# A change to a kernel

A Trainium2 kernel in Tile. Each change is traced through the code before it is run; then its result is given, and at the end why.

## The inputs

From the reference program:

~~~python
D_MODEL = 1024
BATCH = 1
SEQ = 512
DEPTH = 1
D_MIX = D_MODEL
ATT_WIDTH = D_MIX // 2
SSM_WIDTH = D_MIX - ATT_WIDTH
ATT_HEAD_DIM = 64
ATT_V_DIM = 2 * ATT_HEAD_DIM
ATT_HEADS = ATT_WIDTH // ATT_V_DIM
Q_BLOCK = 128
SSM_GROUP = 16
SSM_GROUPS = SSM_WIDTH // SSM_GROUP
SSM_STATE = 64
DT_MIN = 1e-3
DT_MAX = 1e-1
D_FF = 2816
D_IN = 3 * ATT_WIDTH + SSM_WIDTH
EPS = 1e-6
kernel_name = "hybrid_diffattn_s5_macaron_layer"
~~~

The reference program's inputs, by name, type and shape:

~~~text
x: float32 [1, 512, 1024]
ff1_pre_g: float32 [1, 1024]
ff1_w_gate: float32 [1, 1024, 2816]
ff1_w_up: float32 [1, 1024, 2816]
ff1_w_down: float32 [1, 2816, 1024]
ff1_post_g: float32 [1, 1024]
mix_pre_g: float32 [1, 1024]
w_in: float32 [1, 1024, 2048]
lambda_q1: float32 [1, 64]
lambda_k1: float32 [1, 64]
lambda_q2: float32 [1, 64]
lambda_k2: float32 [1, 64]
attn_subln_g: float32 [1, 128]
ssm_a_re: float32 [1, 32, 64]
ssm_a_im: float32 [1, 32, 64]
ssm_log_dt: float32 [1, 32]
ssm_b_re: float32 [1, 32, 64, 16]
ssm_b_im: float32 [1, 32, 64, 16]
ssm_c_re: float32 [1, 32, 16, 64]
ssm_c_im: float32 [1, 32, 16, 64]
ssm_d: float32 [1, 512]
ssm_w_glu: float32 [1, 512, 512]
ssm_b_glu: float32 [1, 512]
ssm_norm_g: float32 [1, 512]
w_out: float32 [1, 1024, 1024]
mix_post_g: float32 [1, 1024]
ff2_pre_g: float32 [1, 1024]
ff2_w_gate: float32 [1, 1024, 2816]
ff2_w_up: float32 [1, 1024, 2816]
ff2_w_down: float32 [1, 2816, 1024]
ff2_post_g: float32 [1, 1024]
~~~

## The kernel

This version passes the check below.

~~~python
from contextlib import ExitStack
import concourse.bass as bass
import concourse.tile as tile
from concourse import mybir
from concourse.masks import make_causal_mask, make_identity
from concourse._compat import with_exitstack
F32 = mybir.dt.float32
F32R = mybir.dt.float32r
BF16 = mybir.dt.bfloat16
I32 = mybir.dt.int32
AF = mybir.ActivationFunctionType
ALU = mybir.AluOpType
AX = mybir.AxisListType
P = 128
SEQ, DM, FF = 512, 1024, 2816
NT = SEQ // P
KD = DM // P
NF = FF // P
HEADS, HD, VD = 4, 64, 128
GROUPS, STATE, CH = 32, 64, 16
SW = GROUPS * CH
GP = GROUPS // 2
TC = 8
NC = SEQ // TC
EPS = 1e-6
LAM_INIT = 0.2
MASK = -1e30
STEPS = 3
PSLOTS = 8
@with_exitstack
def hybrid_layer(
    ctx: ExitStack,
    tc: tile.TileContext,
    x, ff1_pre_g, ff1_w_gate, ff1_w_up, ff1_w_down, ff1_post_g,
    mix_pre_g, w_in, lambda_q1, lambda_k1, lambda_q2, lambda_k2, attn_subln_g,
    ssm_a_re, ssm_a_im, ssm_log_dt, ssm_b_re, ssm_b_im, ssm_c_re, ssm_c_im,
    ssm_d, ssm_w_glu, ssm_b_glu, ssm_norm_g, w_out, mix_post_g,
    ff2_pre_g, ff2_w_gate, ff2_w_up, ff2_w_down, ff2_post_g,
    out,
):
    nc = tc.nc
    act, dve, pool, pe, sp = nc.scalar, nc.vector, nc.gpsimd, nc.tensor, nc.sync
    const = ctx.enter_context(tc.tile_pool(name="const", bufs=1))
    ring = ctx.enter_context(tc.tile_pool(name="ring", bufs=4))
    heap = ctx.enter_context(tc.tile_pool(name="heap", bufs=15))
    gains = ctx.enter_context(tc.tile_pool(name="gains", bufs=2))
    tmp = ctx.enter_context(tc.tile_pool(name="tmp", bufs=6))
    small = ctx.enter_context(tc.tile_pool(name="small", bufs=1))
    psum = ctx.enter_context(tc.tile_pool(name="psum", bufs=4, space=bass.MemoryType.PSUM))
    dram = ctx.enter_context(tc.tile_pool(name="dram", bufs=1, space=bass.MemoryType.DRAM))
    def page(shape, dtype=F32, name="page"):
        return heap.tile(shape, dtype, tag="page", name=name)
    def scratch(shape, dtype=F32, name="scratch"):
        return tmp.tile(shape, dtype, tag="scratch", name=name)
    def tiny(n, name="tiny", bufs=None, dtype=F32):
        return small.tile([P, n], dtype, tag=f"{name}{n}", name=name, bufs=bufs)
    def bank(tag="m", name="bank"):
        return psum.tile([P, 512], F32, tag=tag, name=name)
    ident = const.tile([P, P], F32, name="ident")
    make_identity(nc, ident)
    identb = const.tile([P, P], BF16, name="identb")
    pool.tensor_copy(identb, ident)
    cmask = const.tile([P, P], BF16, name="cmask")
    make_causal_mask(nc, cmask, MASK)
    mhalf = const.tile([P, 1], F32, name="mhalf")
    pool.memset(mhalf, -0.5)
    x_sb = [const.tile([P, DM], F32, name=f"x{t}") for t in range(NT)]
    for t in range(NT):
        act.dma_start(out=x_sb[t], in_=x[0, t * P:(t + 1) * P, :])
    def gain_row(g, n, name):
        tl = gains.tile([P, n], F32, tag="gain", name=name)
        pool.dma_start(out=tl, in_=g[0:1, 0:n].broadcast_to([P, n]))
        return tl
    def split(raw, wh, wl):
        act.copy(wh, raw)
        dve.tensor_tensor(wl, raw, wh.bitcast(F32), ALU.subtract)
    def weights(src, shape):
        raw = ring.tile(shape, F32, tag="raw", name="raw", bufs=3)
        sp.dma_start(out=raw, in_=src)
        wh = ring.tile(shape, F32R, tag="wh", name="wh")
        wl = ring.tile(shape, F32R, tag="wl", name="wl")
        split(raw, wh, wl)
        return wh, wl
    def mm3(ps, a, b, start, stop):
        pe.matmul(ps, a[0], b[0], start=start, stop=False)
        pe.matmul(ps, a[0], b[1], start=False, stop=False)
        pe.matmul(ps, a[1], b[0], start=False, stop=stop)
    def rsqrt_of(parts, eps):
        r = tiny(1, "rinv", bufs=8)
        if len(parts) == 2:
            s = tiny(1, "ssum", bufs=8)
            pool.tensor_tensor(s, parts[0], parts[1], ALU.add)
        else:
            s = parts[0]
        pool.tensor_scalar(r, s, eps, None, ALU.add)
        pool.tensor_tensor(r, r, mhalf, ALU.pow)
        return r
    def sum_sq(src, scale):
        junk = scratch(list(src.shape), BF16, "junk")
        s = tiny(1, "ss", bufs=12)
        act.activation(junk, src, AF.Square, scale=scale, accum_out=s)
        return s
    class Normed:
        def __init__(self, gain):
            self.g = gain_row(gain, DM, "pre_g")
            self.hi = [page([P, 4, SEQ], F32R, "xn_hi") for _ in range(2)]
            self.lo = [page([P, 4, SEQ], F32R, "xn_lo") for _ in range(2)]
        def tile(self, t):
            xt = x_sb[t]
            ss = [sum_sq(xt[:, h * 512:(h + 1) * 512], 1.0 / 32) for h in range(2)]
            r = rsqrt_of(ss, EPS)
            for h in range(2):
                xs = scratch([P, 512], F32, "xs")
                cs = slice(h * 512, (h + 1) * 512)
                dve.scalar_tensor_tensor(xs, xt[:, cs], r, self.g[:, cs], ALU.mult, ALU.mult)
                ps = bank(name="ps_xn")
                for k in range(4):
                    pe.transpose(ps[:, k * P:(k + 1) * P], xs[:, k * P:(k + 1) * P], ident)
                pv = ps.rearrange("p (k t) -> p k t", k=4)
                hi = self.hi[h][:, :, t * P:(t + 1) * P]
                act.copy(hi, pv)
                dve.tensor_tensor(self.lo[h][:, :, t * P:(t + 1) * P], pv, hi.bitcast(F32), ALU.subtract)
        def get(self, k, a=0, b=SEQ):
            return self.hi[k // 4][:, k % 4, a:b], self.lo[k // 4][:, k % 4, a:b]
    def col_weights(w, c0):
        return weights(w[0, :, c0:c0 + P].rearrange("(k p) c -> p k c", p=P), [P, KD, P])
    def col_mm(ps, w, xn, a, b):
        for k in range(KD):
            mm3(ps[:, a:b], (w[0][:, k, :], w[1][:, k, :]), xn.get(k, a, b), k == 0, k == KD - 1)
    def row_products(lhs, w, nf, c0, last, done, hooks={}):
        acc = [bank("acc", "acc") for _ in range(NT)]
        units = {}
        def rhs(f):
            if f // 2 not in units:
                src = w[0, (f // 2) * 256:(f // 2) * 256 + 256, c0:c0 + 512]
                units[f // 2] = weights(src.rearrange("(f p) c -> p f c", p=P), [P, 2, 512])
            u = units[f // 2]
            return u[0][:, f % 2, :], u[1][:, f % 2, :]
        def step(f, t):
            hi, lo = lhs(f)
            ts = slice(t * P, (t + 1) * P)
            mm3(acc[t], (hi[:, ts], lo[:, ts]), rhs(f), f == 0, f == nf - 1)
        for f in range(nf - last):
            for t in range(NT):
                step(f, t)
            if f in hooks:
                hooks[f]()
        for t in range(NT):
            for f in range(nf - last, nf):
                step(f, t)
            done(t, acc[t])
    def out_block(lhs, w, nf, last, gain, half, finished, hooks={}):
        g = gain_row(gain, DM, "post_g")
        keep = page([P, NT, 512], F32, "half0")
        ss0 = {}
        sc, eps = (1.0 / 16, 4 * EPS) if half else (1.0 / 32, EPS)
        def done0(t, ps):
            ss0[t] = sum_sq(ps, sc)
            dve.tensor_tensor(keep[:, t, :], ps, g[:, 0:512], ALU.mult)
        def done1(t, ps):
            ss1 = sum_sq(ps, sc)
            r = rsqrt_of([ss0[t], ss1], eps)
            h1 = scratch([P, 512], F32, "h1")
            dve.tensor_tensor(h1, ps, g[:, 512:1024], ALU.mult)
            dve.scalar_tensor_tensor(x_sb[t][:, 0:512], keep[:, t, :], r, x_sb[t][:, 0:512], ALU.mult, ALU.add)
            dve.scalar_tensor_tensor(x_sb[t][:, 512:1024], h1, r, x_sb[t][:, 512:1024], ALU.mult, ALU.add)
            finished(t)
        row_products(lhs, w, nf, 0, last, done0)
        row_products(lhs, w, nf, 512, last, done1, hooks)
    def gate_up(xn, w_gate, w_up, tick=None):
        h = {}
        def finish(f, ps_g, ps_u):
            if f % 2 == 0:
                h[f // 2] = page([P, 2, 2, SEQ], F32R, "h")
            sg = scratch([P, SEQ], F32, "sg")
            act.activation(sg, ps_g, AF.Silu)
            hf = scratch([P, SEQ], F32, "hf")
            dve.tensor_tensor(hf, sg, ps_u, ALU.mult)
            hi, lo = h[f // 2][:, f % 2, 0, :], h[f // 2][:, f % 2, 1, :]
            act.copy(hi, hf)
            dve.tensor_tensor(lo, hf, hi.bitcast(F32), ALU.subtract)
        lead = 2
        first = []
        for f in range(lead):
            for w in (w_gate, w_up):
                first.append((bank("acc", "ps_gu"), col_weights(w, f * P)))
        for a, b in ((0, 256), (256, 512)):
            for ps, wu in first:
                col_mm(ps, wu, xn, a, b)
        for f in range(lead):
            finish(f, first[2 * f][0], first[2 * f + 1][0])
        for f in range(lead, NF):
            pair = []
            for w in (w_gate, w_up):
                ps = bank("acc", "ps_gu")
                col_mm(ps, col_weights(w, f * P), xn, 0, SEQ)
                pair.append(ps)
                if tick:
                    tick()
            finish(f, *pair)
        return lambda f: (h[f // 2][:, f % 2, 0, :], h[f // 2][:, f % 2, 1, :])
    def horner(z, coefs, n, name):
        acc = tiny(n, name)
        dve.tensor_scalar(acc, z, coefs[0], coefs[1], ALU.mult, ALU.add)
        for c in coefs[2:]:
            dve.tensor_tensor(acc, acc, z, ALU.mult)
            dve.tensor_scalar(acc, acc, c, None, ALU.add)
        return acc
    MAGIC = 12582912.0
    def round_to_int(z, scale, n):
        k = tiny(n, "rk")
        dve.tensor_scalar(k, z, scale, None, ALU.mult)
        dve.tensor_scalar(k, k, MAGIC, None, ALU.add)
        dve.tensor_scalar(k, k, MAGIC, None, ALU.subtract)
        return k
    def reduced(z, k, parts, n):
        r = tiny(n, "rr")
        src = z
        for c in parts:
            dve.scalar_tensor_tensor(r, k, -c, src, ALU.mult, ALU.add)
            src = r
        return r
    def exp_rows(o, z, n):
        y = tiny(n, "ey")
        dve.tensor_scalar(y, z, 175.0, -174.0, ALU.min, ALU.max)
        dve.tensor_scalar(y, y, 0.5, None, ALU.mult)
        k = round_to_int(y, 1.4426950408889634, n)
        r = reduced(y, k, (0.693359375, -2.12194440e-4), n)
        p = horner(r, (1.9875691500e-4, 1.3981999507e-3, 8.3334519073e-3, 4.1665795894e-2,
                       1.6666665459e-1, 5.0000001201e-1), n, "ep")
        dve.tensor_tensor(p, p, r, ALU.mult)
        dve.tensor_tensor(p, p, r, ALU.mult)
        dve.tensor_tensor(p, p, r, ALU.add)
        dve.tensor_scalar(p, p, 1.0, None, ALU.add)
        ki = tiny(n, "eki", dtype=I32)
        dve.tensor_scalar(k, k, 127.0, None, ALU.add)
        dve.tensor_copy(ki, k)
        dve.tensor_single_scalar(ki, ki, 23, ALU.logical_shift_left)
        dve.tensor_tensor(p, p, ki.bitcast(F32), ALU.mult)
        dve.tensor_tensor(o, p, p, ALU.mult)
    def sincos_rows(s_out, c_out, z, n):
        k = round_to_int(z, 0.6366197723675814, n)
        r = reduced(z, k, (1.5703125, 4.837512969970703125e-4, 7.5497899548918821e-8), n)
        z2 = tiny(n, "z2")
        dve.tensor_tensor(z2, r, r, ALU.mult)
        s = horner(z2, (-1.9515295891e-4, 8.3321608736e-3, -1.6666654611e-1), n, "sp")
        dve.tensor_tensor(s, s, z2, ALU.mult)
        dve.tensor_tensor(s, s, r, ALU.mult)
        dve.tensor_tensor(s, s, r, ALU.add)
        c = horner(z2, (2.443315711809948e-5, -1.388731625493765e-3, 4.166664568298827e-2), n, "cp")
        dve.tensor_tensor(c, c, z2, ALU.mult)
        dve.tensor_scalar(c, c, -0.5, None, ALU.add)
        dve.tensor_tensor(c, c, z2, ALU.mult)
        dve.tensor_scalar(c, c, 1.0, None, ALU.add)
        ki = tiny(n, "ski", bufs=2, dtype=I32)
        dve.tensor_copy(ki, k)
        kn = tiny(n, "ski", bufs=2, dtype=I32)
        dve.tensor_single_scalar(kn, ki, 1, ALU.add)
        def bits(src, b, scale, add):
            m = tiny(n, "skm", bufs=1, dtype=I32)
            dve.tensor_single_scalar(m, src, b, ALU.bitwise_and)
            f = tiny(n, "skf", bufs=4)
            dve.tensor_copy(f, m)
            dve.tensor_scalar(f, f, scale, add, ALU.mult, ALU.add)
            return f
        odd = bits(ki, 1, 1.0, 0.0)
        even = bits(ki, 1, -1.0, 1.0)
        ssign = bits(ki, 2, -1.0, 1.0)
        csign = bits(kn, 2, -1.0, 1.0)
        for dst, a, b, sg in ((s_out, s, c, ssign), (c_out, c, s, csign)):
            t1 = tiny(n, "st", bufs=2)
            t2 = tiny(n, "st", bufs=2)
            dve.tensor_tensor(t1, a, even, ALU.mult)
            dve.tensor_tensor(t2, b, odd, ALU.mult)
            dve.tensor_tensor(t1, t1, t2, ALU.add)
            dve.tensor_tensor(dst, t1, sg, ALU.mult)
    def cmul_rows(o, a, b):
        t = tiny(2 * GP, "cm_t").rearrange("p (r g) -> p r g", r=2)
        u = tiny(2 * GP, "cm_u").rearrange("p (r g) -> p r g", r=2)
        dve.tensor_tensor(t, a, b[:, 0:1, :].broadcast_to([P, 2, GP]), ALU.mult)
        dve.tensor_tensor(u, a, b[:, 1:2, :].broadcast_to([P, 2, GP]), ALU.mult)
        dve.tensor_tensor(o[:, 0, :], t[:, 0, :], u[:, 1, :], ALU.subtract)
        dve.tensor_tensor(o[:, 1, :], t[:, 1, :], u[:, 0, :], ALU.add)
    def cmul_wide(o_re, o_im, a_re, a_im, f, g0, ng, inner):
        fr = f[:, 0, g0:g0 + ng].unsqueeze(2).broadcast_to([P, ng, inner])
        fi = f[:, 1, g0:g0 + ng].unsqueeze(2).broadcast_to([P, ng, inner])
        t = [pslot([P, ng, inner], F32, "cw") for _ in range(2)]
        dve.tensor_tensor(t[0], a_re, fr, ALU.mult)
        pool.tensor_tensor(t[1], a_im, fi, ALU.mult)
        dve.tensor_tensor(o_re, t[0], t[1], ALU.subtract)
        t = [pslot([P, ng, inner], F32, "cw") for _ in range(2)]
        dve.tensor_tensor(t[0], a_re, fi, ALU.mult)
        pool.tensor_tensor(t[1], a_im, fr, ALU.mult)
        dve.tensor_tensor(o_im, t[0], t[1], ALU.add)
    class Ssm:
        pass
    S = Ssm()
    slots = []
    def pslot(shape, dtype=F32, name=""):
        if not slots:
            for _ in range(PSLOTS // 4):
                pg = page([P, 4, 512], F32, "pslots")
                slots.extend(pg[:, j, :] for j in range(4))
        sl = slots[len(slots) and pslot.n % len(slots)]
        pslot.n += 1
        n = 1
        for d in shape[1:]:
            n *= d
        sl = sl[0:shape[0], 0:n]
        if len(shape) == 3:
            sl = sl.rearrange("p (a b) -> p a b", a=shape[1])
        if len(shape) == 4:
            sl = sl.rearrange("p (a b c) -> p a b c", a=shape[1], b=shape[2])
        return sl
    pslot.n = 0
    def ssm_small():
        rows = pslot([GP, 3, P], F32, "ssm_rows")
        sp.dma_start(out=rows[:, 0, :], in_=ssm_a_re[0].rearrange("(g two) p -> g (two p)", two=2))
        sp.dma_start(out=rows[:, 1, :], in_=ssm_a_im[0].rearrange("(g two) p -> g (two p)", two=2))
        ldt = const.tile([GP, 2], F32, name="ldt")
        sp.dma_start(out=ldt, in_=ssm_log_dt[0].rearrange("(g two) -> g two", two=2))
        dve.tensor_copy(rows[:, 2, :].rearrange("g (two p) -> g two p", two=2),
                        ldt.unsqueeze(2).broadcast_to([GP, 2, STATE]))
        lamv = pslot([P, 4, HD], F32, "lamv")
        for i, v in enumerate((lambda_q1, lambda_k1, lambda_q2, lambda_k2)):
            pool.dma_start(out=lamv[:, i, :], in_=v[0:1, :].broadcast_to([P, HD]))
        ps = bank(name="ps_par")
        for i in range(3):
            pe.transpose(ps[:, i * GP:(i + 1) * GP], rows[:, i, :], ident[0:GP, 0:GP])
        yield
        lam = const.tile([P, 2, GP], F32, name="lam")
        dve.tensor_copy(lam, ps[:, 0:2 * GP].rearrange("p (r g) -> p r g", r=2))
        args = const.tile([P, GP + 2], F32, name="exp_args")
        dve.tensor_copy(args[:, 0:GP], ps[:, 2 * GP:3 * GP])
        lp = pslot([P, 2, HD], F32, "lamp")
        dve.tensor_tensor(lp, lamv[:, 0:4:2, :], lamv[:, 1:4:2, :], ALU.mult)
        dve.tensor_reduce(args[:, GP:GP + 2], lp, AX.X, ALU.add)
        ex = const.tile([P, GP + 2], F32, name="exp_vals")
        yield
        exp_rows(ex, args, GP + 2)
        yield
        dt = ex[:, 0:GP]
        S.coef = const.tile([P, 2], F32, name="coef")
        pool.memset(S.coef[:, 0:1], 1.0)
        dve.tensor_tensor(S.coef[:, 1:2], ex[:, GP + 1:GP + 2], ex[:, GP:GP + 1], ALU.subtract)
        dve.tensor_scalar(S.coef[:, 1:2], S.coef[:, 1:2], -LAM_INIT, None, ALU.add)
        zr, zi = tiny(GP, "zr"), tiny(GP, "zi")
        dve.tensor_tensor(zr, lam[:, 0, :], dt, ALU.mult)
        dve.tensor_tensor(zi, lam[:, 1, :], dt, ALU.mult)
        mag = const.tile([P, GP], F32, name="mag")
        exp_rows(mag, zr, GP)
        yield
        ph = [const.tile([P, 2, GP], F32, name=f"phase{i}") for i in range(10)]
        sincos_rows(ph[0][:, 1, :], ph[0][:, 0, :], zi, GP)
        yield
        a = [const.tile([P, 2, GP], F32, name=f"a{i}") for i in range(3)]
        dve.tensor_tensor(a[0], ph[0], mag.unsqueeze(1).broadcast_to([P, 2, GP]), ALU.mult)
        for i in range(2):
            cmul_rows(a[i + 1], a[i], a[i])
        for i in range(9):
            cmul_rows(ph[i + 1], ph[i], ph[i])
        yield
        r8 = const.tile([P, GP], F32, name="r8")
        dve.tensor_tensor(r8, mag, mag, ALU.mult)
        dve.tensor_tensor(r8, r8, r8, ALU.mult)
        dve.tensor_tensor(r8, r8, r8, ALU.mult)
        den = tiny(GP, "den")
        d2 = tiny(GP, "d2")
        dve.tensor_tensor(den, lam[:, 0, :], lam[:, 0, :], ALU.mult)
        dve.tensor_tensor(d2, lam[:, 1, :], lam[:, 1, :], ALU.mult)
        dve.tensor_tensor(den, den, d2, ALU.add)
        dve.reciprocal(den, den)
        num = const.tile([P, 2, GP], F32, name="num")
        dve.tensor_copy(num, a[0])
        dve.tensor_scalar(num[:, 0, :], num[:, 0, :], -1.0, None, ALU.add)
        cl = const.tile([P, 2, GP], F32, name="conj_lam")
        dve.tensor_tensor(cl, lam, den.unsqueeze(1).broadcast_to([P, 2, GP]), ALU.mult)
        dve.tensor_scalar(cl[:, 1, :], cl[:, 1, :], -1.0, None, ALU.mult)
        fac = const.tile([P, 2, GP], F32, name="bfac")
        cmul_rows(fac, num, cl)
        yield
        S.a, S.ph, S.r8, S.fac = a, ph, r8, fac
        drow = pslot([GROUPS, CH], F32, "drow")
        sp.dma_start(out=drow, in_=ssm_d[0].rearrange("(g h) -> g h", h=CH))
        psd = bank(name="ps_d")
        pe.transpose(psd[0:CH, 0:GROUPS], drow, ident[0:GROUPS, 0:GROUPS])
        dcol = const.tile([CH, GROUPS], F32, name="dcol")
        dve.tensor_copy(dcol, psd[0:CH, 0:GROUPS])
        S.dcol = dcol
    def ssm_tables():
        cs = page([P, 2, GP, NC], F32, "phases")
        pool.memset(cs[:, 0, :, 0:1], 1.0)
        pool.memset(cs[:, 1, :, 0:1], 0.0)
        n = 1
        i = 3
        while n < NC:
            for g0 in range(0, GP, 8):
                gs = slice(g0, g0 + 8)
                cmul_wide(cs[:, 0, gs, n:2 * n], cs[:, 1, gs, n:2 * n],
                          cs[:, 0, gs, 0:n], cs[:, 1, gs, 0:n], S.ph[i], g0, 8, n)
                yield
            n *= 2
            i += 1
        S.cs_d = dram.tile([P, 2 * GP * NC], F32, name="cs_d")
        S.im_d = dram.tile([P, 4, 1024], F32, name="im_d")
        S.om_d = dram.tile([P, 4, 1024], F32, name="om_d")
        sp.dma_start(out=S.cs_d, in_=cs.rearrange("p r g c -> p (r g c)"))
        bt = pslot([P, 2, GP, CH], F32, "bt")
        sp.dma_start(out=bt[:, 0], in_=ssm_b_re[0].rearrange("(g two) p h -> (two p) g h", two=2))
        sp.dma_start(out=bt[:, 1], in_=ssm_b_im[0].rearrange("(g two) p h -> (two p) g h", two=2))
        prep = page([P, 4, 512], F32, "prep")
        bb = prep[:, 0, :].rearrange("p (r g h) -> p r g h", r=2, g=GP)
        c0 = prep[:, 1, :].rearrange("p (r g h) -> p r g h", r=2, g=GP)
        b2 = prep[:, 2, :].rearrange("p (g h) -> p g h", h=CH)
        c2 = prep[:, 3, :].rearrange("p (g h) -> p g h", h=CH)
        cmul_wide(bb[:, 0], bb[:, 1], bt[:, 0], bt[:, 1], S.fac, 0, GP, CH)
        yield
        for ri, c in enumerate((ssm_c_re, ssm_c_im)):
            ct = pslot([P, 4, 2, STATE], F32, "ct")
            for dup in range(2):
                sp.dma_start(out=ct[:, :, dup, :], in_=c[0].rearrange("(q g) h p -> (g h) q p", q=4))
            psc = bank(name="ps_c")
            for q in range(4):
                pe.transpose(psc[:, q * P:(q + 1) * P], ct[:, q].rearrange("p d s -> p (d s)"), ident)
            pv = psc.rearrange("p (g two h) -> p two g h", two=2, h=CH)
            for two in range(2):
                rows = slice(two * 64, two * 64 + 64)
                dve.tensor_copy(c0[rows, ri], pv[rows, two])
            yield
        for two in range(2):
            rows = slice(two * 64, two * 64 + 64)
            dve.tensor_copy(b2[0:64, two::2, :], bb[rows, 0])
            dve.tensor_copy(b2[64:128, two::2, :], bb[rows, 1])
            dve.tensor_copy(c2[0:64, two::2, :], c0[rows, 0])
            dve.tensor_scalar(c2[64:128, two::2, :], c0[rows, 1], -1.0, None, ALU.mult)
        S.prep = (bb, b2, c0, c2)
        S.kd = kd = dram.tile([CH, GROUPS, 112 + P], F32, name="kd")
        zt = pslot([CH, 112], F32, "zt")
        pool.memset(zt, 0.0)
        for q in range(4):
            sp.dma_start(out=kd[:, q * 8:q * 8 + 8, 0:112], in_=zt.unsqueeze(1).broadcast_to([CH, 8, 112]))
    def ssm_maps(blk):
        if True:
            bb, b2, c0, c2 = S.prep
            kd = S.kd
            g0 = blk * 4
            itca = page([P, 2, 2, 4, TC, CH], F32, "itca")
            it = itca[:, 0]
            dve.tensor_copy(it[:, :, :, 7, :], bb[:, :, g0:g0 + 4, :])
            m, i = 1, 0
            while m < TC:
                iv = it.rearrange("p r g t h -> p r g (t h)")
                src = slice((TC - m) * CH, TC * CH)
                dst = slice((TC - 2 * m) * CH, (TC - m) * CH)
                cmul_wide(iv[:, 0, :, dst], iv[:, 1, :, dst], iv[:, 0, :, src], iv[:, 1, :, src],
                          S.a[i], g0, 4, m * CH)
                yield
                m *= 2
                i += 1
            imom = page([P, 2, 1024], F32, "imom")
            imv = imom[:, 0, :].rearrange("p (r g s) -> p r g s", r=2, g=4)
            for ri in range(2):
                ps = bank(name="ps_it")
                for g in range(4):
                    pe.transpose(ps[:, g * P:(g + 1) * P], it[:, ri, g].rearrange("p t h -> p (t h)"), ident)
                act.copy(imv[:, ri], ps.rearrange("p (g s) -> p g s", g=4))
                yield
            ca = itca[:, 1]
            cv = ca.rearrange("p r g t h -> p r g (t h)")
            cmul_wide(ca[:, 0, :, 0, :], ca[:, 1, :, 0, :], c0[:, 0, g0:g0 + 4, :], c0[:, 1, g0:g0 + 4, :],
                      S.a[0], g0, 4, CH)
            yield
            m, i = 1, 0
            while m < TC:
                src = slice(0, m * CH)
                dst = slice(m * CH, 2 * m * CH)
                cmul_wide(cv[:, 0, :, dst], cv[:, 1, :, dst], cv[:, 0, :, src], cv[:, 1, :, src],
                          S.a[i], g0, 4, m * CH)
                yield
                m *= 2
                i += 1
            om = imom[:, 1, :].rearrange("p (g s) -> p g s", g=8)
            for two in range(2):
                rows = slice(two * 64, two * 64 + 64)
                dve.tensor_copy(om[0:64, two::2, :], cv[rows, 0])
                dve.tensor_scalar(om[64:128, two::2, :], cv[rows, 1], -1.0, None, ALU.mult)
            yield
            for q in range(2):
                ksb = pslot([CH, 4, P], F32, "ksb")
                gs = slice(blk * 8 + q * 4, blk * 8 + q * 4 + 4)
                ps = bank(name="ps_k")
                for g in range(4):
                    gg = blk * 8 + q * 4 + g
                    pe.matmul(ps[0:CH, g * P:g * P + CH], b2[:, gg, :], c2[:, gg, :],
                              start=(g == 0), stop=False, skip_group_check=True)
                    pe.matmul(ps[0:CH, g * P + CH:(g + 1) * P], b2[:, gg, :], om[:, q * 4 + g, 0:112],
                              start=False, stop=(g == 3), skip_group_check=True)
                act.copy(ksb, ps[0:CH].rearrange("p (g s) -> p g s", g=4))
                dd = pslot([CH, 4, CH], F32, "dd")
                pool.tensor_tensor(dd, S.dcol[:, gs].unsqueeze(2).broadcast_to([CH, 4, CH]),
                                   ident[0:CH, 0:CH].unsqueeze(1).broadcast_to([CH, 4, CH]), ALU.mult)
                pool.tensor_tensor(ksb[:, :, 0:CH], ksb[:, :, 0:CH], dd, ALU.add)
                sp.dma_start(out=kd[:, gs, 112:112 + P], in_=ksb)
                yield
            sp.dma_start(out=S.im_d[:, blk, :], in_=imom[:, 0, :])
            sp.dma_start(out=S.om_d[:, blk, :], in_=imom[:, 1, :])
    def ssm_parameters():
        yield from ssm_small()
        yield from ssm_tables()
        for blk in range(4):
            yield from ssm_maps(blk)
    def ssm_load_states():
        S.cs = page([P, 2, GP, NC], F32, "phases")
        sp.dma_start(out=S.cs.rearrange("p r g c -> p (r g c)"), in_=S.cs_d)
        S.im = []
        for j in range(2):
            t = page([P, 2, 1024], F32, "im")
            sp.dma_start(out=t, in_=S.im_d[:, 2 * j:2 * j + 2, :])
            S.im += [t[:, 0], t[:, 1]]
    def ssm_load_outputs():
        S.mm, S.om = [], []
        for j in range(2):
            t = page([P, 2, 1024], F32, "om")
            sp.dma_start(out=t, in_=S.om_d[:, 2 * j:2 * j + 2, :])
            S.om += [t[:, 0], t[:, 1]]
            t = page([P, 2, 1024], F32, "mm")
            tv = t.rearrange("p b (g s) -> p (b g) s", s=P)
            for tau in range(TC):
                sp.dma_start(out=tv[tau * CH:(tau + 1) * CH],
                             in_=S.kd[:, j * 16:j * 16 + 16, 112 - 16 * tau:240 - 16 * tau])
            S.mm += [t[:, 0], t[:, 1]]
    ud = dram.tile([SW, SEQ], F32, name="ud")
    def ssm_project(xn):
        units = [(bank("acc", "ps_u"), col_weights(w_in, 1536 + j * P)) for j in range(4)]
        for a, b in ((0, 256), (256, 512)):
            for ps, wu in units:
                col_mm(ps, wu, xn, a, b)
        for j, (ps, _) in enumerate(units):
            ut = scratch([P, TC, NC], F32, "ut")
            act.copy(ut, ps.rearrange("p (c t) -> p t c", t=TC))
            act.dma_start(out=ud[j * P:(j + 1) * P, :], in_=ut.rearrange("p t c -> p (t c)"))
        S.u = page([P, GROUPS, NC], F32, "u")
        for hf in range(2):
            src = ud[hf * 256:(hf + 1) * 256, :].rearrange("(g h) (t c) -> t h g c", h=CH, t=TC)
            for tau in range(TC):
                sp.dma_start(out=S.u[tau * CH:(tau + 1) * CH, hf * 16:hf * 16 + 16, :], in_=src[tau])
        S.g = page([P, 4, SW], F32, "g")
        S.x = {}
    def ssm_states(blk):
        imv = S.im[blk].rearrange("p (r g s) -> p r g s", r=2, g=4)
        ps = bank(name="ps_s")
        pv = ps.rearrange("p (r gc) -> p r gc", r=2)
        for g in range(4):
            for two in range(2):
                for ri in range(2):
                    pe.matmul(pv[two * 64:two * 64 + 64, ri, g * NC:(g + 1) * NC],
                              imv[:, ri, g, two * 64:two * 64 + 64], S.u[:, blk * 8 + g * 2 + two, :],
                              start=True, stop=True, skip_group_check=True)
        gs = slice(blk * 4, blk * 4 + 4)
        cos = S.cs[:, 0, gs, :].rearrange("p g c -> p (g c)").unsqueeze(1).broadcast_to([P, 2, 256])
        sin = S.cs[:, 1, gs, :].rearrange("p g c -> p (g c)").unsqueeze(1).broadcast_to([P, 2, 256])
        tcos = scratch([P, 2, 256], F32, "tcos")
        tsin = scratch([P, 2, 256], F32, "tsin")
        dve.tensor_tensor(tcos, pv, cos, ALU.mult)
        dve.tensor_tensor(tsin, pv, sin, ALU.mult)
        z = scratch([P, 2, 256], F32, "z")
        pool.tensor_tensor(z[:, 0], tcos[:, 0], tsin[:, 1], ALU.add)
        pool.tensor_tensor(z[:, 1], tcos[:, 1], tsin[:, 0], ALU.subtract)
        w = scratch([P, 2, 256], F32, "w")
        for ri in range(2):
            for g in range(4):
                cs = slice(g * NC, (g + 1) * NC)
                dve.tensor_tensor_scan(w[:, ri, cs], S.r8[:, blk * 4 + g:blk * 4 + g + 1].broadcast_to([P, NC]),
                                       z[:, ri, cs], 0.0, ALU.mult, ALU.add)
        wcos = scratch([P, 2, 256], F32, "wcos")
        wsin = scratch([P, 2, 256], F32, "wsin")
        dve.tensor_tensor(wcos, w, cos, ALU.mult)
        pool.tensor_tensor(wsin, w, sin, ALU.mult)
        xt = scratch([P, 8, NC], F32, "xt")
        pool.memset(xt[:, :, 0:1], 0.0)
        v = lambda tl, ri, rows: tl[rows, ri, :].rearrange("p (g c) -> p g c", g=4)[:, :, 0:NC - 1]
        for two in range(2):
            rows = slice(two * 64, two * 64 + 64)
            dve.tensor_tensor(xt[0:64, two::2, 1:NC], v(wcos, 0, rows), v(wsin, 1, rows), ALU.subtract)
            dve.tensor_tensor(xt[64:128, two::2, 1:NC], v(wcos, 1, rows), v(wsin, 0, rows), ALU.add)
        S.x[blk] = xt
    def ssm_outputs(blk):
        mm = S.mm[blk].rearrange("p (g i par h) -> p g par i h", g=8, i=4, par=2)
        om = S.om[blk].rearrange("p (g i par h) -> p g par i h", g=8, i=4, par=2)
        ps = bank(name="ps_y")
        for par in range(2):
            for g in range(8):
                o = ps[par * 64:par * 64 + 64, g * 64:(g + 1) * 64]
                pe.matmul(o, S.u[:, blk * 8 + g, :], mm[:, g, par], start=(g == 0), stop=False, skip_group_check=True)
                pe.matmul(o, S.x[blk][:, g, :], om[:, g, par], start=False, stop=(g == 7), skip_group_check=True)
        act.activation(S.g[:, :, blk * P:(blk + 1) * P].rearrange("p i (g h) -> p i g h", h=CH),
                       ps.rearrange("p (g i h) -> p i g h", g=8, i=4), AF.Gelu_apprx_tanh)
    def glu_init():
        S.wg = [weights(ssm_w_glu[0, j * 256:(j + 1) * 256, :].rearrange("(k p) c -> p k c", p=P), [P, 2, SW])
                for j in range(2)]
        S.bias = gain_row(ssm_b_glu, SW, "b_glu")
        S.ng = gain_row(ssm_norm_g, SW, "norm_g")
        S.o = [page([P, 4, SEQ], F32R, "o_ssm") for _ in range(2)]
    def glu(i):
        gi = S.g[:, i, :]
        ps = bank(name="ps_gt")
        for k in range(4):
            pe.transpose(ps[:, k * P:(k + 1) * P], gi[:, k * P:(k + 1) * P], ident)
        gh = scratch([P, 512], F32R, "gh")
        gl = scratch([P, 512], F32R, "gl")
        split(ps, gh, gl)
        pz = bank(name="ps_z")
        for k in range(4):
            ks = slice(k * P, (k + 1) * P)
            mm3(pz, (gh[:, ks], gl[:, ks]), (S.wg[k // 2][0][:, k % 2, :], S.wg[k // 2][1][:, k % 2, :]),
                k == 0, k == 3)
        zt = scratch([P, 512], F32, "zt2")
        dve.tensor_tensor(zt, pz, S.bias, ALU.add)
        th = scratch([P, 512], F32, "th")
        act.activation(th, zt, AF.Tanh, scale=0.5)
        og = scratch([P, 512], F32, "og")
        dve.scalar_tensor_tensor(og, th, 1.0, gi, ALU.add, ALU.mult)
        ss = sum_sq(og, 0.5 / (512.0 ** 0.5))
        r = rsqrt_of([ss], EPS)
        rh = tiny(1, "rh", bufs=4)
        pool.tensor_scalar(rh, r, 0.5, None, ALU.mult)
        dve.scalar_tensor_tensor(og, og, rh, S.ng, ALU.mult, ALU.mult)
        po = bank(name="ps_os")
        for k in range(4):
            pe.transpose(po[:, k * P:(k + 1) * P], og[:, k * P:(k + 1) * P], ident)
        pv = po.rearrange("p (k par c) -> p k par c", k=4, par=2)
        for par in range(2):
            hi = S.o[0][:, :, 2 * i + par::TC]
            act.copy(hi, pv[:, :, par, :])
            dve.tensor_tensor(S.o[1][:, :, 2 * i + par::TC], pv[:, :, par, :], hi.bitcast(F32), ALU.subtract)
    A = Ssm()
    def att_values(xn):
        A.v = page([P, NT, HEADS * VD], F32, "v")
        row_products(xn.get, w_in, KD, 1024, 2, lambda t, ps: act.copy(A.v[:, t, :], ps))
        A.sub = const.tile([P, VD], F32, name="subln")
        pool.dma_start(out=A.sub, in_=attn_subln_g[0:1, :].broadcast_to([P, VD]))
        dve.tensor_scalar(A.sub, A.sub, 1.0 - LAM_INIT, None, ALU.mult)
        A.o = []
    def att_project(h, xn):
        qk = page([P, 3, SEQ], F32, "qk")
        ps = bank("acc", "ps_q")
        col_mm(ps, col_weights(w_in, h * P), xn, 0, SEQ)
        pool.memset(qk[64:128, 0, :], 0.0)
        pool.memset(qk[0:64, 1, :], 0.0)
        act.mul(qk[0:64, 0, :], ps[0:64], HD ** -0.5)
        act.mul(qk[64:128, 1, :], ps[64:128], HD ** -0.5)
        ps = bank("acc", "ps_k2")
        col_mm(ps, col_weights(w_in, 512 + h * P), xn, 0, SEQ)
        act.copy(qk[:, 2, :], ps)
        return qk
    def attend(h, qk):
        if h % 2 == 0:
            A.o.append(page([P, 2, 2, SEQ], F32R, "o_att"))
        po = bank("acc", "ps_o")
        for i in range(NT):
            n = (i + 1) * P
            pr, ssum = [], tiny(2, "psum", bufs=4)
            for c in range(2):
                ps = bank(name="ps_sc")
                pe.matmul(ps[:, 0:n], qk[:, c, i * P:(i + 1) * P], qk[:, 2, 0:n], start=True, stop=False)
                pe.matmul(ps[:, i * P:n], identb, cmask, start=False, stop=True)
                mx = tiny(1, "mx", bufs=8)
                dve.tensor_reduce(mx, ps[:, 0:n], AX.X, ALU.max, negate=True)
                p = scratch([P, SEQ], F32, "p")
                act.activation(p[:, 0:n], ps[:, 0:n], AF.Exp, bias=mx, accum_out=ssum[:, c:c + 1])
                pr.append(p)
            rc = tiny(2, "rc", bufs=4)
            dve.reciprocal(rc, ssum)
            dve.tensor_tensor(rc, rc, S.coef, ALU.mult)
            dve.tensor_scalar(pr[0][:, 0:n], pr[0][:, 0:n], rc[:, 0:1], None, ALU.mult)
            dve.scalar_tensor_tensor(pr[0][:, 0:n], pr[1][:, 0:n], rc[:, 1:2], pr[0][:, 0:n], ALU.mult, ALU.add)
            pt = bank(name="ps_at")
            for kb in range(i + 1):
                pe.transpose(pt[:, kb * P:(kb + 1) * P], pr[0][:, kb * P:(kb + 1) * P], ident)
            at = scratch([P, SEQ], F32, "at")
            act.copy(at[:, 0:n], pt[:, 0:n])
            os = slice(i * VD, (i + 1) * VD)
            for kb in range(i + 1):
                pe.matmul(po[:, os], at[:, kb * P:(kb + 1) * P], A.v[:, kb, h * VD:(h + 1) * VD],
                          start=(kb == 0), stop=(kb == i), skip_group_check=True)
            ss = sum_sq(po[:, os], 1.0 / (VD ** 0.5))
            r = rsqrt_of([ss], EPS)
            on = scratch([P, VD], F32, "on")
            dve.scalar_tensor_tensor(on, po[:, os], r, A.sub, ALU.mult, ALU.mult)
            pq = bank(name="ps_ot")
            pe.transpose(pq[:, 0:P], on, ident)
            hi = A.o[h // 2][:, h % 2, 0, i * P:(i + 1) * P]
            act.copy(hi, pq[:, 0:P])
            dve.tensor_tensor(A.o[h // 2][:, h % 2, 1, i * P:(i + 1) * P], pq[:, 0:P], hi.bitcast(F32), ALU.subtract)
    xn = Normed(ff1_pre_g)
    for t in range(NT):
        xn.tile(t)
    background = ssm_parameters()
    def tick():
        for _ in range(STEPS):
            next(background, None)
    lhs = gate_up(xn, ff1_w_gate, ff1_w_up, tick)
    for _ in background:
        pass
    def next_norm(gain):
        box = {}
        def fin(t):
            if "n" not in box:
                box["n"] = Normed(gain)
            box["n"].tile(t)
        return box, fin
    box, fin = next_norm(mix_pre_g)
    out_block(lhs, ff1_w_down, NF, 6, ff1_post_g, True, fin, {1: ssm_load_states, 13: ssm_load_outputs})
    xn = box["n"]
    ssm_project(xn)
    for b in range(4):
        ssm_states(b)
    att_values(xn)
    for b in range(4):
        ssm_outputs(b)
    qk = {0: att_project(0, xn)}
    glu_init()
    for i in range(4):
        glu(i)
    qk[1] = att_project(1, xn)
    attend(0, qk[0])
    qk[2] = att_project(2, xn)
    attend(1, qk[1])
    qk[3] = att_project(3, xn)
    attend(2, qk[2])
    attend(3, qk[3])
    def mixed(f):
        if f < 4:
            return S.o[0][:, f, :], S.o[1][:, f, :]
        f -= 4
        return A.o[f // 2][:, f % 2, 0, :], A.o[f // 2][:, f % 2, 1, :]
    class WOut:
        def __getitem__(self, idx):
            b, rows, cols = idx
            r0 = (rows.start + 512) % 1024
            return w_out[b, r0:r0 + 256, cols]
    box, fin = next_norm(ff2_pre_g)
    out_block(mixed, WOut(), 8, 4, mix_post_g, False, fin)
    xn = box["n"]
    lhs = gate_up(xn, ff2_w_gate, ff2_w_up)
    def store(t):
        act.dma_start(out=out[0, t * P:(t + 1) * P, :], in_=x_sb[t])
    out_block(lhs, ff2_w_down, NF, 6, ff2_post_g, True, store)
_INS = [
    "x", "ff1_pre_g", "ff1_w_gate", "ff1_w_up", "ff1_w_down", "ff1_post_g",
    "mix_pre_g", "w_in", "lambda_q1", "lambda_k1", "lambda_q2", "lambda_k2", "attn_subln_g",
    "ssm_a_re", "ssm_a_im", "ssm_log_dt", "ssm_b_re", "ssm_b_im", "ssm_c_re", "ssm_c_im",
    "ssm_d", "ssm_w_glu", "ssm_b_glu", "ssm_norm_g", "w_out", "mix_post_g",
    "ff2_pre_g", "ff2_w_gate", "ff2_w_up", "ff2_w_down", "ff2_post_g",
]
_OUTS = [((1, 512, 1024), "float32")]
def kernel(**inputs):
    import numpy as _np
    import concourse.bacc as _bacc
    import concourse.tile as _tile
    from concourse import mybir as _mybir
    from concourse.bass_utils import run_bass_kernel_spmd as _run
    nc = _bacc.Bacc("TRN2", target_bir_lowering=False, num_devices=1)
    arrays, args = {}, []
    for name in _INS:
        a = _np.ascontiguousarray(inputs[name])
        arrays[f"in_{name}_dram"] = a
        args.append(nc.dram_tensor(f"in_{name}_dram", a.shape, _mybir.dt.from_np(a.dtype), kind="ExternalInput").ap())
    for i, (shape, dtype) in enumerate(_OUTS):
        dt = _mybir.dt.from_np(_np.dtype(dtype))
        args.append(nc.dram_tensor(f"out_{i}_dram", shape, dt, kind="ExternalOutput").ap())
    with _tile.TileContext(nc) as tc:
        hybrid_layer(tc, *args)
    r = _run(nc, [arrays], core_ids=[0])
    got = tuple(r.results[0][f"out_{i}_dram"] for i in range(len(_OUTS)))
    return got[0]
~~~

## The check

Each version is built for the chip and then run in the instruction-level simulator with its race detector on. The run must end, and the outputs must be finite and agree with the reference within bounds. A version can fail by a data race, a semaphore race, a deadlock, NaN or inf, wrong values, a read of memory that it has not written, or a refusal by the build. The simulator fills memory that was never written with NaN and refuses most reads of bytes that still belong to an earlier tile. Tile gives a tile its slot at its first write; tiles of one tag take their slots in the order in which the code first writes them, while other ready work may be reordered; a deadlock over slots is found when the kernel is built. The race detector takes semaphore waits and drains, with what follows from them, as order. Queue order serves between TensorE's matmuls and transposes, except in the row-tile case below; on another engine it does not order a compute instruction's write after an earlier compute instruction's read, whatever the distance. It also counts as data races, when nothing orders them, two engines on one PSUM bank and 32-partition quadrant, reads included; two matmuls from different row tiles of one tiling mode into one bank and quadrant; and two Pool instructions in which different Q7 cores both read or both write the same 16 partitions, the cores being counted from each operand's start partition. A wait on an engine's compute instruction covers its earlier compute instructions. Most reads of SBUF or PSUM bytes last written under another tensor's name are refused, padding included.

## Change 1, to the kernel above

~~~diff
--- before.py
+++ after.py
@@ -25,7 +25,7 @@
 EPS = 1e-6
 LAM_INIT = 0.2
 MASK = -1e30
-STEPS = 3
+SHARE = 2.5
 PSLOTS = 8
 @with_exitstack
 def hybrid_layer(
@@ -327,7 +327,7 @@
         ps = bank(name="ps_par")
         for i in range(3):
             pe.transpose(ps[:, i * GP:(i + 1) * GP], rows[:, i, :], ident[0:GP, 0:GP])
-        yield
+        yield 0.8
         lam = const.tile([P, 2, GP], F32, name="lam")
         dve.tensor_copy(lam, ps[:, 0:2 * GP].rearrange("p (r g) -> p r g", r=2))
         args = const.tile([P, GP + 2], F32, name="exp_args")
@@ -336,9 +336,9 @@
         dve.tensor_tensor(lp, lamv[:, 0:4:2, :], lamv[:, 1:4:2, :], ALU.mult)
         dve.tensor_reduce(args[:, GP:GP + 2], lp, AX.X, ALU.add)
         ex = const.tile([P, GP + 2], F32, name="exp_vals")
-        yield
+        yield 0.8
         exp_rows(ex, args, GP + 2)
-        yield
+        yield 2.5
         dt = ex[:, 0:GP]
         S.coef = const.tile([P, 2], F32, name="coef")
         pool.memset(S.coef[:, 0:1], 1.0)
@@ -349,17 +349,17 @@
         dve.tensor_tensor(zi, lam[:, 1, :], dt, ALU.mult)
         mag = const.tile([P, GP], F32, name="mag")
         exp_rows(mag, zr, GP)
-        yield
+        yield 2.5
         ph = [const.tile([P, 2, GP], F32, name=f"phase{i}") for i in range(10)]
         sincos_rows(ph[0][:, 1, :], ph[0][:, 0, :], zi, GP)
-        yield
+        yield 4.5
         a = [const.tile([P, 2, GP], F32, name=f"a{i}") for i in range(3)]
         dve.tensor_tensor(a[0], ph[0], mag.unsqueeze(1).broadcast_to([P, 2, GP]), ALU.mult)
         for i in range(2):
             cmul_rows(a[i + 1], a[i], a[i])
         for i in range(9):
             cmul_rows(ph[i + 1], ph[i], ph[i])
-        yield
+            yield 0.4
         r8 = const.tile([P, GP], F32, name="r8")
         dve.tensor_tensor(r8, mag, mag, ALU.mult)
         dve.tensor_tensor(r8, r8, r8, ALU.mult)
@@ -378,7 +378,7 @@
         dve.tensor_scalar(cl[:, 1, :], cl[:, 1, :], -1.0, None, ALU.mult)
         fac = const.tile([P, 2, GP], F32, name="bfac")
         cmul_rows(fac, num, cl)
-        yield
+        yield 0.8
         S.a, S.ph, S.r8, S.fac = a, ph, r8, fac
         drow = pslot([GROUPS, CH], F32, "drow")
         sp.dma_start(out=drow, in_=ssm_d[0].rearrange("(g h) -> g h", h=CH))
@@ -398,7 +398,7 @@
                 gs = slice(g0, g0 + 8)
                 cmul_wide(cs[:, 0, gs, n:2 * n], cs[:, 1, gs, n:2 * n],
                           cs[:, 0, gs, 0:n], cs[:, 1, gs, 0:n], S.ph[i], g0, 8, n)
-                yield
+                yield 0.4 + 0.0043 * 8 * n
             n *= 2
             i += 1
         S.cs_d = dram.tile([P, 2 * GP * NC], F32, name="cs_d")
@@ -414,7 +414,7 @@
         b2 = prep[:, 2, :].rearrange("p (g h) -> p g h", h=CH)
         c2 = prep[:, 3, :].rearrange("p (g h) -> p g h", h=CH)
         cmul_wide(bb[:, 0], bb[:, 1], bt[:, 0], bt[:, 1], S.fac, 0, GP, CH)
-        yield
+        yield 0.8
         for ri, c in enumerate((ssm_c_re, ssm_c_im)):
             ct = pslot([P, 4, 2, STATE], F32, "ct")
             for dup in range(2):
@@ -426,7 +426,7 @@
             for two in range(2):
                 rows = slice(two * 64, two * 64 + 64)
                 dve.tensor_copy(c0[rows, ri], pv[rows, two])
-            yield
+            yield 0.8
         for two in range(2):
             rows = slice(two * 64, two * 64 + 64)
             dve.tensor_copy(b2[0:64, two::2, :], bb[rows, 0])
@@ -454,7 +454,7 @@
                 dst = slice((TC - 2 * m) * CH, (TC - m) * CH)
                 cmul_wide(iv[:, 0, :, dst], iv[:, 1, :, dst], iv[:, 0, :, src], iv[:, 1, :, src],
                           S.a[i], g0, 4, m * CH)
-                yield
+                yield 0.4 + 0.0043 * 4 * m * CH
                 m *= 2
                 i += 1
             imom = page([P, 2, 1024], F32, "imom")
@@ -464,19 +464,19 @@
                 for g in range(4):
                     pe.transpose(ps[:, g * P:(g + 1) * P], it[:, ri, g].rearrange("p t h -> p (t h)"), ident)
                 act.copy(imv[:, ri], ps.rearrange("p (g s) -> p g s", g=4))
-                yield
+                yield 0.8
             ca = itca[:, 1]
             cv = ca.rearrange("p r g t h -> p r g (t h)")
             cmul_wide(ca[:, 0, :, 0, :], ca[:, 1, :, 0, :], c0[:, 0, g0:g0 + 4, :], c0[:, 1, g0:g0 + 4, :],
                       S.a[0], g0, 4, CH)
-            yield
+            yield 0.8
             m, i = 1, 0
             while m < TC:
                 src = slice(0, m * CH)
                 dst = slice(m * CH, 2 * m * CH)
                 cmul_wide(cv[:, 0, :, dst], cv[:, 1, :, dst], cv[:, 0, :, src], cv[:, 1, :, src],
                           S.a[i], g0, 4, m * CH)
-                yield
+                yield 0.4 + 0.0043 * 4 * m * CH
                 m *= 2
                 i += 1
             om = imom[:, 1, :].rearrange("p (g s) -> p g s", g=8)
@@ -484,7 +484,7 @@
                 rows = slice(two * 64, two * 64 + 64)
                 dve.tensor_copy(om[0:64, two::2, :], cv[rows, 0])
                 dve.tensor_scalar(om[64:128, two::2, :], cv[rows, 1], -1.0, None, ALU.mult)
-            yield
+            yield 0.8
             for q in range(2):
                 ksb = pslot([CH, 4, P], F32, "ksb")
                 gs = slice(blk * 8 + q * 4, blk * 8 + q * 4 + 4)
@@ -501,7 +501,7 @@
                                    ident[0:CH, 0:CH].unsqueeze(1).broadcast_to([CH, 4, CH]), ALU.mult)
                 pool.tensor_tensor(ksb[:, :, 0:CH], ksb[:, :, 0:CH], dd, ALU.add)
                 sp.dma_start(out=kd[:, gs, 112:112 + P], in_=ksb)
-                yield
+                yield 0.8
             sp.dma_start(out=S.im_d[:, blk, :], in_=imom[:, 0, :])
             sp.dma_start(out=S.om_d[:, blk, :], in_=imom[:, 1, :])
     def ssm_parameters():
@@ -696,9 +696,14 @@
     for t in range(NT):
         xn.tile(t)
     background = ssm_parameters()
+    credit = [0.0]
     def tick():
-        for _ in range(STEPS):
-            next(background, None)
+        credit[0] += SHARE
+        while credit[0] > 0:
+            cost = next(background, None)
+            if cost is None:
+                break
+            credit[0] -= cost
     lhs = gate_up(xn, ff1_w_gate, ff1_w_up, tick)
     for _ in background:
         pass
~~~

### Trace

1. The diff, hunk by hunk.
 - `STEPS = 3` becomes `SHARE = 2.5`. It is a Python constant.
 - In `ssm_small`, bare `yield`s become 0.8, 0.8, 2.5, 2.5, 4.5 and 0.8. The single yield after the `ph` loop moves into the loop, so there are nine of 0.4. Touched around them: `ps_par` bank, `tiny` tags, const tiles.
 - In `ssm_tables`, the `cmul_wide` yield becomes `0.4 + 0.0043 * 8 * n`, and the others 0.8. Touched: `phases` and `prep` (tag "page"), `pslot` views.
 - In `ssm_maps`, the doubling yields become `0.4 + 0.0043 * 4 * m * CH`, and the others 0.8. Touched: `itca` and `imom` (tag "page"), banks of tag "m".
 - `tick` spends a credit: it adds `SHARE`, then runs segments while credit is positive.
 No operand, shape or engine changes. Only the place of background code among the `gate_up` code changes.

2. Does every yield give a number, so that `credit[0] -= cost` cannot meet None early? The 7 original sites of `ssm_small` are covered (one now in the loop), as are those of the tables and of the maps: the doubling loops, the two `imv` trips, the first `ca`, the `om` copy and the two `ksb` trips. None comes only from `next(background, None)` at exhaustion, which breaks. All costs are positive, so the loop ends.

3. Total costs.
 - `ssm_small`: 0.8 + 0.8 + 2.5 + 2.5 + 4.5 + 9 × 0.4 + 0.8 = 15.5.
 - Tables: n = 1, 2, 4, 8, 16, 32, twice each. That is 12 × 0.4 + 2 × 0.0344 × 63 = 9.1344, plus 3 × 0.8, giving 11.5344.
 - One map block: each doubling loop has m = 1, 2, 4, costing 1.2 + 0.0043 × 64 × 7 = 3.1264. Two loops plus six times 0.8 give 11.0528.
 - Before block 0: 27.0344. Total: 27.0344 + 44.2112 = 71.2456.
 `gate_up` ticks twice for each f from 2 to 21, 40 ticks or 100 credits, so the background ends inside the loop, at tick 29. The old pacing had 7 + 15 + 48 = 70 yields, 3 per tick, ending near tick 24. The background is now more spread out.

4. Does the yield within the `ph` loop break anything? `cmul_rows(ph[i + 1], ph[i], ph[i])` writes `ph[1]` to `ph[9]`. The tables read `S.ph[i]` only after `S.a, S.ph, S.r8, S.fac = a, ph, r8, fac`, which stands after the loop. The tags `cm_t32` and `cm_u32` have one buffer, and each tile's uses end within its own call. `gate_up` uses none of those tags. That closes.

5. PSUM: the background uses tag "m" and `gate_up` uses "acc", four banks each. Each "m" bank is filled and evacuated by code without another page request in between, except `ps_it`, whose evacuation writes `imom`. That leads to the page pool.

6. Page pool: `heap` has `bufs=15`, all tag "page". Which pages live during `gate_up`?
 - `xn_hi` and `xn_lo`: 4 pages, read by `col_mm` for every f up to 21 through `xn.get`.
 - `h[f // 2]`: one per even f, written in `finish`, read in `row_products` after `gate_up`. None is freed within `gate_up`.
 - `pslots`: PSLOTS // 4 = 2 pages, used by `cw`, `ksb` and `dd` through block 3.
 - `prep`: 1 page, read through block 3 (`b2`, `c0`, `c2`, `bb`).
 - `phases`: freed after its copy to `cs_d`, long before block 3.
 - `itca` and `imom`: 2 pages per block, `itca` held to the `om` copies and `imom` to the end of the block.
 So while a block holds both, the fixed load is 4 + 2 + 1 + 2 = 9, leaving 6 for h.

7. Old pacing as a check of that count: block 3 starts at segment 22 + 36 + 1 = 59, and its `imom` is made in segment 62, which falls in tick 21. Tick k belongs to f = 2 + (k − 1) // 2, so f = 12, and `finish(12)` has not run. The h pages then number 6 (f = 0 to 11). 9 + 6 = 15 fits exactly. Afterwards `h[6]` waits for block 3's pages, whose remaining code asks for no further page, so it can finish. The count agrees with the passing version.

8. New pacing: a segment runs at the first tick k with 2.5k above the cost already paid.
 - Block 2 `itca`: paid 27.0344 + 22.1056 = 49.14, tick 20, f = 11.
 - Block 2 `imom`: paid 52.2664, tick 21 (52.5), f = 12.
 - `finish(12)` after tick 22 asks for `h[6]`. Live: 4 + 6 + 2 + 1 + 2 = 15, so `h[6]` waits for block 2's pages. The rest of block 2 requests no page, so one slot comes free and this wait can resolve.
 - Block 3 `itca`: paid 60.1928, tick 25 (62.5), f = 14. Live: 4 + 7 h + 2 + 1 = 14, and `itca` takes the fifteenth.
 - Block 3 `imom`: paid 63.3192. Tick 25 gives only 62.5, so tick 26, still f = 14, before `finish(14)`. It needs a sixteenth slot.

9. Can any of the 15 be freed before block 3's `imom` is first written, by `act.copy(imv[:, ri], ...)`?
 - `itca`: its remaining readers include the om copies, which write `imom`, and those follow `imom`'s slot. Not freed.
 - `prep` and the `pslots` pages: the block 3 `ksb` matmuls read `b2` and `om`, and `om` is in `imom`; `ksb` is then written into `pslots`. Not freed.
 - `xn`: freed after f = 21, but `acc` has four banks, and `finish(14)` must write `h[7]`, a page written later in code order than `imom`. Its banks are held, so f = 16 and later cannot proceed. Not freed.
 - h[0] to h[6]: read by the down projection, which needs all of `gate_up`. Not freed.

10. Could reordering help? Tiles of one tag are first written in code order, so `imom` cannot precede `h[6]` (`finish(12)`, after tick 22) nor wait behind `h[7]`. Even if `h[7]` came first, it would need a slot that does not exist. Every holder waits on `imom`, and `imom` waits on a holder: a cycle independent of schedule.

11. Weighing: data order, values and operands are untouched. The single fault is certain: seven h pages ahead of the last `imom` make 16 pages live in 15 slots, where the old pacing had six. The forecast is a slot deadlock found while the kernel is built.

Verdict before the run: it deadlocks (chance of passing: 4 in 100).

### Result

The version passed the check.

## Why change 1 passed

A near version deadlocked:

~~~text
DeadlockException: Deadlock detected!
Tile b_glu_4217 (needed by I-4218, InstDMACopy from kernel.py::72) is waiting for a slot of tag 'gain' of pool 'gains' (bufs=2); all of that tag's slots are held by post_g_2562, pre_g_3235.
Tile h_1918 (needed by I-1923, InstTensorCopy from kernel.py::180) is waiting for a slot of tag 'page' of pool 'heap' (bufs=15); all of that tag's slots are held by h_1109, h_1323, h_1507, h_1717, h_443, h_570, h_851, itca_1867, prep_1239, pslots_487, pslots_488, xn_hi_103, xn_hi_104, xn_lo_105, xn_lo_106.
[cut]
~~~

From that version to this one:

~~~diff
--- before.py
+++ after.py
@@ -26,5 +26,5 @@
 LAM_INIT = 0.2
 MASK = -1e30
-SHARE = 2
+SHARE = 2.5
 PSLOTS = 8
 @with_exitstack
~~~

The tightest place is `imom` of block 3. Paid cost before it is 63.3192, so it runs in tick 26, at f = 14, with seven `h` pages in code ahead of it. Four `xn`, two `pslots`, `prep`, `itca` and seven `h` fill all 15 slots.

One slot still comes free. `pslot` calls number 60 before block 0 and 32 per block. Block 3's `ca` chain, which never touches `imom`, makes calls 168 to 183; the last four land on slots 4 to 7. The remaining `ksb` and `dd` calls, 184 to 187, land on slots 0 to 3. So the last use of the second `pslots` page does not wait for `imom`, though it stands after the `imv` copies in the code, and its slot can go to `imom`. This count comes from the code; no run prints that release.

Under `SHARE = 2`, block 2's `itca` falls in tick 25 and `h[7]` (`finish(14)`, after tick 26) precedes block 2's `imom` (tick 27). The message agrees: `h_1918` waits behind seven `h` and `itca_1867`. Block 3 still needs both `pslots` pages and `prep`. With 2.5, block 2's `imom` comes in tick 21 with six `h` pages: exactly 15. Rules: slots at first write, in code order (stated in the check), and release after all accessors (Tile's).

On a chip. No chip run of this version is shown, and a pass in the simulator leaves that open.

The trace in hindsight. Step 9 went wrong: "`ksb` is then written into `pslots`. Not freed." It treated two pages as one tile and never counted where the last `ksb` and `dd` fall. `sl = slots[len(slots) and pslot.n % len(slots)]`, with 60 calls before the blocks and 32 in each, puts those four in the first page. The second page is free once the `ca` chain ends, and that chain does not read `imom`.

Step 10's "it would need a slot that does not exist" and "Every holder waits on `imom`", and step 11's "certain", rest on this. Step 6 carried the same assumption of two pages through block 3.

Step 9 also said `acc` banks stay held until `h[7]` is written. `finish` reads both banks into scratch (`sg`, `hf`) before it writes `h`, so f = 16 can proceed. By the count of six scratch buffers and four banks, the last f = 21 matmul group still cannot start, so `xn` does stay held. The tick arithmetic in steps 3 and 8 recounts correctly.

To carry over. When a pacing change moves page requests against each other, count live slots per tile at each request, and for views rotated over several tiles count which tile the last remaining uses reach, since a tile whose last use does not depend on the waiting request frees its slot.
